# A change to a kernel

A Trainium2 kernel in Tile. Each change is traced through the code before it is run; then its result is given, and at the end why.

## The inputs

From the reference program:

~~~python
D_MODEL = 1024
BATCH = 1
SEQ = 2048
DEPTH = 1
DEC_BATCH = 8
DEC_SEQ = 8
PAST_LEN = 4096
PAGE_SIZE = 128
ATT_HEADS = 8
ATT_KV_HEADS = 2
ATT_GROUP = ATT_HEADS // ATT_KV_HEADS
ATT_HEAD_DIM = 64
ATT_WIDTH = ATT_HEADS * ATT_HEAD_DIM
KV_WIDTH = ATT_KV_HEADS * ATT_HEAD_DIM
WINDOW = 128
ATT_BLOCK = 128
ROPE_THETA = 10000.0
GLA_HEADS = 4
GLA_WIDTH = D_MODEL // 2
GLA_DV = GLA_WIDTH // GLA_HEADS
GLA_KEY_WIDTH = GLA_WIDTH // 2
GLA_DK = GLA_KEY_WIDTH // GLA_HEADS
GLA_GATE_RANK = 16
GLA_GATE_TAU = 16.0
GLA_CHUNK = 16
EPS = 1e-6
NEG = -1e30
IN_COLS = 2 * ATT_WIDTH + 2 * KV_WIDTH + 2 * GLA_KEY_WIDTH + 2 * GLA_WIDTH + GLA_GATE_RANK + 2 * D_MODEL
kernel_name = "hybrid_swa_sink_gla_parallel_adaln_step"
_drawn_inputs = setup_inputs
def setup_inputs(seed: int = 0) -> dict:
    key = jax.random.key(seed)
    ks = jax.random.split(key, 24)
    f32 = jnp.float32
    win = min(WINDOW, PAST_LEN)
    def nrm(k, shape, s=1.0):
        return jax.random.normal(k, shape, f32) * s
    return {
        'x_prompt': nrm(ks[0], (BATCH, SEQ, D_MODEL)),
        'x_sample': nrm(ks[1], (DEC_BATCH, DEC_SEQ, D_MODEL)),
        'cache_win_k': nrm(ks[2], (DEPTH, DEC_BATCH, win, ATT_KV_HEADS, ATT_HEAD_DIM)),
        'cache_win_v': nrm(ks[3], (DEPTH, DEC_BATCH, win, ATT_KV_HEADS, ATT_HEAD_DIM)),
        'state_gla': nrm(ks[4], (DEPTH, DEC_BATCH, GLA_HEADS, GLA_DK, GLA_DV)),
        'c_prompt': nrm(ks[5], (BATCH, D_MODEL)),
        'c_sample': nrm(ks[6], (DEC_BATCH, D_MODEL)),
        'norm_g': 1.0 + nrm(ks[7], (DEPTH, D_MODEL), 0.02),
        'w_ada': nrm(ks[8], (DEPTH, D_MODEL, 3 * D_MODEL), D_MODEL ** -0.5),
        'b_ada': nrm(ks[9], (DEPTH, 3 * D_MODEL), 0.02),
        'w_in': nrm(ks[10], (DEPTH, D_MODEL, IN_COLS), D_MODEL ** -0.5),
        'q_norm_g': 1.0 + nrm(ks[11], (DEPTH, ATT_HEAD_DIM), 0.02),
        'k_norm_g': 1.0 + nrm(ks[12], (DEPTH, ATT_HEAD_DIM), 0.02),
        'attn_sinks': nrm(ks[13], (DEPTH, ATT_HEADS), 0.5),
        'w_gla_gate': nrm(ks[14], (DEPTH, GLA_GATE_RANK, GLA_KEY_WIDTH), GLA_GATE_RANK ** -0.5),
        'b_gla_gate': nrm(ks[15], (DEPTH, GLA_KEY_WIDTH), 0.02),
        'gla_norm_g': 1.0 + nrm(ks[16], (DEPTH, GLA_DV), 0.02),
        'w_branch_att': nrm(ks[17], (DEPTH, ATT_WIDTH, D_MODEL), ATT_WIDTH ** -0.5),
        'w_branch_gla': nrm(ks[18], (DEPTH, GLA_WIDTH, D_MODEL), GLA_WIDTH ** -0.5),
        'w_out': nrm(ks[19], (DEPTH, D_MODEL, D_MODEL), D_MODEL ** -0.5),
    }
def setup_inputs(seed=0):
    import zlib
    import numpy as np
    out = dict(_drawn_inputs(seed))
    spreads = {}
    factors = {'q_norm_g': 200.0,
     'k_norm_g': 26.575,
     'attn_sinks': 200.0,
     'b_gla_gate': 4.985,
     'gla_norm_g': 61.586}
    for name, (base, spread) in spreads.items():
        noise = np.random.default_rng([zlib.crc32(name.encode()), seed]).standard_normal(out[name].shape)
        drawn = base * np.exp(spread * noise) if base else spread * noise
        out[name] = __import__('jax').numpy.asarray(drawn.astype(out[name].dtype))
    for name, factor in factors.items():
        out[name] = (out[name] * factor).astype(out[name].dtype)
    return out
~~~

## The kernel

This version passes the check below. Parts that the changes do not touch are left out, as marked.

~~~python
from contextlib import ExitStack
import numpy as np
import concourse.bass as bass
import concourse.tile as tile
from concourse import mybir
F32 = mybir.dt.float32
F32R = mybir.dt.float32r
I32 = mybir.dt.int32
AF = mybir.ActivationFunctionType
ALU = mybir.AluOpType
AX = mybir.AxisListType
PSUM = bass.MemoryType.PSUM
DRAM = bass.MemoryType.DRAM
P = 128
D = 1024
NC = 8
NPT = 16
ST = 64
EPS = 1e-6
NEG = -1e30
NQK = 640
NA1 = 784
def f(ap):
    return ap.bitcast(F32)
class K:
    def __init__(self, tc, ins, outs):
        self.tc = tc
        self.nc = tc.nc
        self.i = ins
        self.o = outs
def mm3(nc, out, lh, rh, first, last):
    (l0, l1), (r0, r1) = lh, rh
    nc.tensor.matmul(out, l0, r0, start=first, stop=False)
    nc.tensor.matmul(out, l0, r1, start=False, stop=False)
    nc.tensor.matmul(out, l1, r0, start=False, stop=last)
def prologue(k, cp):
    nc, I = k.nc, k.i
    k.cT = cp.tile([P, NC, 32], F32, tag="cT", name="cT")
    nc.sync.dma_start(k.cT, I["cT"])
    k.ident = cp.tile([P, P], F32, tag="ident", name="ident")
    nc.sync.dma_start(k.ident, I["ident"])
    k.bT = cp.tile([P, 2, NC], F32, tag="bT", name="bT")
    nc.sync.dma_start(k.bT, I["b_adaT"])
    k.sel9 = cp.tile([P, 9], F32, tag="sel9", name="sel9")
    nc.sync.dma_start(k.sel9, I["sel9"])
    k.ng = cp.tile([P, NC], F32, tag="ng", name="ng")
    nc.sync.dma_start(k.ng, I["norm_gT"])
    k.mhalf = cp.tile([P, 16], F32, tag="mhalf", name="mhalf")
    nc.gpsimd.memset(k.mhalf, -0.5)
    k.A = cp.tile([P, NC, 9], F32, tag="A", name="A")
    k.B = cp.tile([P, NC, 9], F32, tag="B", name="B")
    e = cp.tile([P, NC, 32], F32, tag="e", name="e")
# ... lines 53 to 56 left out
def c_rows(k, sp, pp, w, name):
    nc = k.nc
    n = int(np.prod(w[0].shape[1:]))
    ps = pp.tile([P, 512], F32, tag="pt", name=name)
    for d in range(NC):
        r = slice(d % 4 * 32, d % 4 * 32 + 32)
        nc.tensor.matmul(ps[r, :n], k.cT[:, d, :], w[d], start=(d < 4), stop=(d >= 4),
                         tile_position=(0, r.start), skip_group_check=True)
    m = sp.tile([P, 512], F32, tag="crows", name="s" + name, bufs=2)
    nc.vector.tensor_copy(m[:, :n], ps[:, :n])
    return m
def modulation(k, sp, pp, midway):
    nc = k.nc
    w = [sp.tile([P, NC, 2, P], F32, tag=f"wada{j}", name=f"wada{j}") for j in range(NC)]
    w1 = [sp.tile([P, NA1], F32, tag=f"w1_{j}", name=f"w1_{j}") for j in range(NC)]
    for j in range(NC):
        if j == NC // 2:
            midway()
        nc.sync.dma_start(w[j], k.i["w_ada"][j])
        nc.sync.dma_start(w1[j], k.i["w_a1"][:, j, :])
    m = [None] * NC
    for j in range(NC + 1):
        if j < NC:
            m[j] = c_rows(k, sp, pp, [w[j][:, d] for d in range(NC)], f"mod{j}")
        if j > 0:
            d = j - 1
            ps = pp.tile([P, 2, 9], F32, tag="pt", name=f"modT{d}")
            for u in range(2):
                nc.tensor.matmul(ps[:, u, :], m[d][:, u * P:(u + 1) * P], k.sel9, start=True, stop=True)
            nc.vector.tensor_scalar(k.B[:, d, :], ps[:, 0, :], k.bT[:, 0, d:d + 1], None, op0=ALU.add)
            nc.vector.tensor_scalar(k.A[:, d, :], ps[:, 1, :], k.bT[:, 1, d:d + 1], 1.0, op0=ALU.add, op1=ALU.add)
            nc.vector.tensor_scalar(k.A[:, d, :], k.A[:, d, :], k.ng[:, d:d + 1], None, op0=ALU.mult)
            yield d, w1[d]
def rstd_small(k, pool, ssq, T, n, name, tag):
    nc = k.nc
    w = ssq.shape[-1]
    r = pool.tile([P, w], F32, tag=tag, name=name, bufs=4)
    nc.gpsimd.tensor_scalar(r[:T], ssq[:T], 1.0 / n, EPS, op0=ALU.mult, op1=ALU.add)
    nc.gpsimd.tensor_tensor(r[:T], r[:T], k.mhalf[:T, :w], op=ALU.pow)
    return r
def phase_a1(k, cp, dp):
    tc, nc, I, O = k.tc, k.nc, k.i, k.o
    k.h_dram = {}
    k.oa_dram = {}
    with ExitStack() as es:
        wp = es.enter_context(tc.tile_pool(name="a1w", bufs=1))
        xp = es.enter_context(tc.tile_pool(name="a1x", bufs=2))
        ps_f = es.enter_context(tc.tile_pool(name="a1pf", bufs=1, space=PSUM))
        ps_d = es.enter_context(tc.tile_pool(name="a1pd", bufs=2, space=PSUM))
        ps_s = es.enter_context(tc.tile_pool(name="a1ps", bufs=2, space=PSUM))
        ps_o = es.enter_context(tc.tile_pool(name="a1po", bufs=1, space=PSUM))
        ps_t = es.enter_context(tc.tile_pool(name="a1pt", bufs=2, space=PSUM))
        whi = wp.tile([P, NC, NA1], F32R, tag="whi", name="whi")
        wlo = wp.tile([P, NC, NA1], F32R, tag="wlo", name="wlo")
        cw = es.enter_context(tc.tile_pool(name="a1c", bufs=1))
        ctx = {}
        def load(i):
            T = P if i < NPT else ST
            c = ctx[i] = {"T": T}
            c["x"] = xp.tile([P, D], F32, tag="x", name=f"x{i}", bufs=3)
            nc.sync.dma_start(c["x"][:T], I["x_prompt"][i * P:(i + 1) * P, :] if i < NPT else I["x_sample"])
        load(k.tiles[0])
        load(k.tiles[1])
        with tc.tile_pool(name="a1m", bufs=1) as mp:
            for d, w in modulation(k, mp, ps_t, lambda: load(k.tiles[2])):
                nc.scalar.copy(whi[:, d, :], w)
                nc.vector.tensor_tensor(wlo[:, d, :], w, f(whi[:, d, :]), op=ALU.subtract)
        sp = es.enter_context(tc.tile_pool(name="a1s", bufs=2, reuse_waits="tile"))
        trig = cw.tile([P, 17, 2, 64], F32, tag="trig", name="trig")
        nc.sync.dma_start(trig, I["trig"])
        gq = cw.tile([P, 2, 2, 64], F32, tag="gq", name="gq")
        nc.sync.dma_start(gq, I["qk_g"])
        ck = es.enter_context(tc.tile_pool(name="a1k", bufs=1))
        sink = ck.tile([P, 8], F32, tag="sink", name="sink")
        nc.sync.dma_start(sink, I["sinks"])
        nc.gpsimd.tensor_scalar(sink, sink, 8.0, None, op0=ALU.mult)
        band = ck.tile([P, 2, P], F32, tag="band", name="band")
        nc.sync.dma_start(band, I["band"])
        band2 = ck.tile([P, 2, P], F32, tag="band2", name="band2")
        nc.sync.dma_start(band2[:, 0, :], I["band"][:, 1, :])
        nc.sync.dma_start(band2[:, 1, :], I["band"][:, 0, :])
        kThi = ck.tile([P, 3, P], F32R, tag="kThi", name="kThi")
        kTlo = ck.tile([P, 3, P], F32R, tag="kTlo", name="kTlo")
        def front(i):
            c = ctx[i]
            T, x = c["T"], c["x"]
            early = i in k.tiles[:2]
            xn = xp.tile([P, D], F32, tag="xh", name=f"xn{i}", bufs=4)
            ssq = xp.tile([P, 1], F32, tag="ssq", name=f"ssq{i}")
            nc.scalar.activation(xn[:T], x[:T], AF.Square, accum_out=ssq[:T])
            rs = rstd_small(k, xp, ssq, T, D, f"rs{i}", "rs")
            nc.gpsimd.tensor_scalar(xn[:T], x[:T], rs[:T, 0:1], 1.0, op0=ALU.mult, op1=ALU.mult)
            h = xp.tile([P, NC, P], F32, tag="xh", name=f"h{i}", bufs=4)
            for g in range(2):
                pt = ps_f.tile([P, 4, P], F32, tag="pf", name=f"pt{i}_{g}")
                for j in range(4):
                    d = g * 4 + j
                    nc.tensor.transpose(pt[:, j, :T], xn[:T, d * P:(d + 1) * P], k.ident[:T, :T])
                if early:
                    nc.vector.tensor_copy(h[:, g * 4:g * 4 + 4, :], pt)
                elif i < NPT:
                    for j in range(4):
                        d = g * 4 + j
                        nc.scalar.activation(h[:, d, :], pt[:, j, :], AF.Identity,
                                             bias=k.B[:, d, 0:1], scale=k.A[:, d, 0:1])
                else:
                    hv = h[:, g * 4:g * 4 + 4, :T].rearrange("p d (b t) -> p d b t", b=8)
                    Ab = k.A[:, g * 4:g * 4 + 4, 1:9].unsqueeze(3).to_broadcast((P, 4, 8, 8))
                    Bb = k.B[:, g * 4:g * 4 + 4, 1:9].unsqueeze(3).to_broadcast((P, 4, 8, 8))
                    nc.vector.tensor_tensor(hv, pt[:, :, :T].rearrange("p d (b t) -> p d b t", b=8), Ab, op=ALU.mult)
                    nc.vector.tensor_tensor(hv, hv, Bb, op=ALU.add)
            hs = xp.tile([P, 2, NC, P], F32R, tag="hs", name=f"hs{i}")
            for d in range(NC if early else 1):
                ds = slice(d, d + 1) if early else slice(0, NC)
                if early:
                    nc.scalar.activation(h[:, d, :], h[:, d, :], AF.Identity, bias=k.B[:, d, 0:1], scale=k.A[:, d, 0:1])
                nc.vector.tensor_copy(hs[:, 0, ds, :T], h[:, ds, :T])
                nc.vector.tensor_tensor(hs[:, 1, ds, :T], h[:, ds, :T], f(hs[:, 0, ds, :T]), op=ALU.subtract)
            hd = dp.tile([P, 2, NC, T], F32R, tag=f"hd{i}", name=f"hd{i}")
            nc.sync.dma_start(f(hd), f(hs[:, :, :, :T]))
            k.h_dram[i] = hd
            c["hs"] = hs
        def dense(i):
            c = ctx[i]
            T, hs = c["T"], c["hs"]
            raw = sp.tile([P, NA1], F32, tag="raw", name=f"raw{i}", bufs=2)
            rg = ((0, 512), (512, NA1))
            early = k.tiles.index(i)
            pool, tag = (ps_s, "sc") if early == 1 else (ps_d, "pd")
            pd = [pool.tile([P, 512], F32, tag=tag, name=f"pd{i}_{lo}") for lo, _ in rg]
            steps = [(d, u) for u in range(2) for d in range(NC)]
            if early < 2:
                steps.sort()
            for d, u in steps:
                lo, hi = rg[u]
                for n, (a, b) in enumerate(((0, 0), (0, 1), (1, 0))):
                    nc.tensor.matmul(pd[u][:T, :hi - lo], hs[:, a, d, :T], (whi, wlo)[b][:, d, lo:hi],
                                     start=(d == 0 and n == 0), stop=(d == NC - 1 and n == 2))
            for u, (lo, hi) in enumerate(rg):
                nc.scalar.copy(raw[:T, lo:hi], pd[u][:T, :hi - lo])
            c["raw"] = raw
        def rope(i):
            c = ctx[i]
            T, raw = c["T"], c["raw"]
            sq = sp.tile([P, NQK], F32, tag="sq", name=f"sq{i}", bufs=1)
            nc.scalar.activation(sq[:T], raw[:T, 0:NQK], AF.Square)
            ss = sp.tile([P, 10], F32, tag="ss", name=f"ss{i}")
            nc.vector.reduce_sum(ss[:T], sq[:T].rearrange("p (h d) -> p h d", d=64), axis=AX.X)
            rq = rstd_small(k, sp, ss, T, 64, f"rq{i}", "rq")
            qk = raw[:, 0:NQK].rearrange("p (h d) -> p h d", d=64)
            n0 = 8 if i < NPT else 0
            nc.vector.tensor_tensor(qk[:T, n0:10], qk[:T, n0:10],
                                    rq[:T, n0:10].unsqueeze(2).to_broadcast((T, 10 - n0, 64)), op=ALU.mult)
            v = sp.tile([P, P], F32, tag="v", name=f"v{i}", bufs=6)
            nc.scalar.copy(v[:T], raw[:T, NQK:NQK + P])
            nc.scalar.copy(k.lr[:T, i, 0:16], raw[:T, NQK + P:NA1])
            tab = sp.tile([P, 2, 2, 64], F32, tag="tab", name=f"tab{i}")
            for u in range(2):
                nc.gpsimd.tensor_tensor(tab[:T, u], trig[:T, i], gq[:T, u], op=ALU.mult)
            r1 = sp.tile([P, 10, 64], F32, tag="r1", name=f"r1{i}")
            r2 = sp.tile([P, 10, 64], F32, tag="r2", name=f"r2{i}")
# ... lines 218 to 225 left out
            rq_ = sp.tile([P, 4, 2, 64], F32, tag="rq_", name=f"rq_{i}", bufs=3)
            rk = sp.tile([P, 2, 64], F32, tag="rk", name=f"rk{i}", bufs=3)
# ... lines 228 to 234 left out
        def split_t(i, c, pt, dst_hi, dst_lo, src):
            nc.scalar.copy(dst_hi, src)
            nc.vector.tensor_tensor(dst_lo, src, f(dst_hi), op=ALU.subtract)
        def softmax(i, sm, mx, n, sk, w, rq):
            nm = sp.tile([P, n], F32, tag="nm", name=f"nm{i}")
            es_ = sp.tile([P, n], F32, tag="es", name=f"es{i}")
            dn = sp.tile([P, n], F32, tag="dn", name=f"dn{i}")
            if rq is not None:
                nc.vector.tensor_tensor(mx, mx, rq, op=ALU.mult)
                rs = sp.tile([P, n], F32, tag="rs8", name=f"rs8{i}")
# ... lines 245 to 257 left out
        def attna(i):
# ... lines 259 to 261 left out
            pq = ps_s.tile([P, 4, P], F32, tag="sc", name=f"pq{i}")
            for j in range(4):
                nc.tensor.transpose(pq[:, j, :], q[:, j].rearrange("p a d -> p (a d)"), k.ident)
            qT = sp.tile([P, 2, 4, P], F32R, tag="qT", name=f"qT{i}")
            split_t(i, c, pq, qT[:, 0], qT[:, 1], pq)
            pk = ps_s.tile([P, 4, P], F32, tag="sc", name=f"pk{i}")
# ... lines 268 to 277 left out
            sm = sp.tile([P, 8, 2 * P], F32, tag="sm", name=f"sm{i}", bufs=3)
            mx = sp.tile([P, 8], F32, tag="mx", name=f"mx{i}")
            for g in range(2):
                scs = [ps_s.tile([P, 2, 2 * P], F32, tag="sc", name=f"sc{i}_{g}_{u}") for u in range(2)]
# ... lines 282 to 295 left out
        def attnb(i):
            c, cprev = ctx[i], ctx.get(i - 1)
            sm, order = c["sm"], c["order"]
            nk = len(order)
            po = ps_o.tile([P, 4, P], F32, tag="po", name=f"po{i}")
            pT = sp.tile([P, 2, 8, P], F32, tag="pT", name=f"pT{i}", bufs=1)
            for n, s in enumerate(order):
                for g in range(2):
                    pt = ps_t.tile([P, 4, P], F32, tag="pt", name=f"pp{i}_{n}_{g}")
                    for j in range(4):
                        nc.tensor.transpose(pt[:, j, :], sm[:, g * 4 + j, n * P:(n + 1) * P], k.ident)
                    (nc.scalar.copy if g else nc.vector.tensor_copy)(pT[:, n, g * 4:g * 4 + 4, :], pt)
            for n, s in enumerate(order):
                vv = (cprev if s == 0 else c)["v"]
                for kv in range(2):
                    nc.tensor.matmul(po[kv * 64:kv * 64 + 64], vv[:, kv * 64:kv * 64 + 64], pT[:, n, kv * 4:kv * 4 + 4, :],
                                     start=(n == 0), stop=(n == nk - 1), skip_group_check=True)
            oT = sp.tile([P, 4, P], F32, tag="oT", name=f"oT{i}")
            nc.scalar.copy(oT, po)
            od = dp.tile([P, 4, P], F32, tag=f"od{i}", name=f"od{i}")
            nc.sync.dma_start(od, oT)
            k.oa_dram[i] = od
        def attn_sample():
# ... lines 319 to 321 left out
            W = P + ST
# ... lines 323 to 327 left out
            pq = ps_t.tile([P, 4, P], F32, tag="pt", name="spq")
            for g in range(4):
                nc.tensor.transpose(pq[:, g, :T], q[:T, g].rearrange("p a d -> p (a d)"), k.ident[:T, :T])
            qT = sp.tile([P, 8, 4, 8], F32, tag="sqT", name="sqT", bufs=1)
            nc.scalar.copy(qT, pq[:, :, :T].rearrange("p g (b t) -> p b g t", b=8))
            kvc = sp.tile([P, 2, 8, P], F32, tag="sm", name="skvc", bufs=3)
# ... lines 334 to 336 left out
            msk = sp.tile([P, 2, W], F32, tag="smk", name="smk", bufs=1)
            nc.sync.dma_start(msk, I["smask"])
            ssk = sp.tile([P, 2, 2], F32, tag="ssk", name="ssk", bufs=1)
            nc.sync.dma_start(ssk, I["ssinks"])
            nc.gpsimd.tensor_scalar(ssk, ssk, 8.0, None, op0=ALU.mult)
            kT = sp.tile([P, 8, W], F32, tag="skT", name="skT", bufs=1)
            for g in range(2):
                pt = ps_t.tile([P, 4, P], F32, tag="pt", name=f"spk{g}")
# ... lines 345 to 347 left out
            pt = ps_t.tile([P, 4, P], F32, tag="pt", name="spkn")
            nc.tensor.transpose(pt[:, 0, :T], kk[:T].rearrange("p a d -> p (a d)"), k.ident[:T, :T])
            nc.vector.tensor_copy(kT[:, :, P:W], pt[:, 0:1, :T].to_broadcast((P, 8, T)))
            sm = sp.tile([P, 4, W], F32, tag="sm", name="ssm", bufs=3)
            mx = sp.tile([P, 4], F32, tag="mx", name="smx")
            for bg in range(2):
                for kv in range(2):
                    sc = ps_s.tile([P, 2, 2 * P], F32, tag="sc", name=f"ssc{bg}_{kv}")
# ... lines 356 to 367 left out
            pT = sp.tile([P, 2, 4, P], F32, tag="pT", name="spT", bufs=1)
            pt = ps_t.tile([P, 4, P], F32, tag="pt", name="spp0")
# ... lines 370 to 372 left out
            pt = ps_t.tile([P, 4, P], F32, tag="pt", name="spp1")
# ... lines 374 to 376 left out
            po = ps_o.tile([P, 4, P], F32, tag="po", name="spo")
            for kv in range(2):
                rows = slice(kv * 64, kv * 64 + 64)
                for bg in range(2):
                    pv = pT[:, :, bg * 2 + kv, :].rearrange("p s (b g t) -> p s b g t", b=4, g=4)
                    ov = po[rows, :, bg * 32:bg * 32 + 32].rearrange("p g (b t) -> p b g t", b=4)
                    nc.tensor.matmul(ov, v[:ST, rows], pv[:ST, 1], start=True, stop=False, skip_group_check=True)
                    for bl in range(4):
                        nc.tensor.matmul(ov[:, bl], vc[:, bg * 4 + bl, rows], pv[:, 0, bl],
                                         start=False, stop=(bl == 3), skip_group_check=True)
            oT = sp.tile([P, 4, ST], F32, tag="oT", name="soT")
            nc.scalar.copy(oT, po[:, :, :ST])
            od = dp.tile([P, 4, ST], F32, tag="od_s", name="od_s")
            nc.sync.dma_start(od, oT)
            k.oa_dram[i] = od
        def a(i):
            attna(i) if i < NPT else attn_sample()
        def b(i):
            if i < NPT:
                attnb(i)
        def gate(i):
            if i == k.tiles[0]:
                gate_rows(k, xp, sp, ps_t, dp)
        pipeline(k.tiles, ((front, 1), (a, 4), (b, 5), (load, 0), (rope, 3), (dense, 2), (gate, 5)), skip=(load, 3))
def pipeline(items, stages, skip=(None, 0)):
    for n in range(len(items) + max(lag for _, lag in stages)):
        for fn, lag in stages:
            if (skip[1] if fn is skip[0] else 0) <= n - lag < len(items):
                fn(items[n - lag])
def phase_a2(k, cp, dp):
    tc, nc, I, O = k.tc, k.nc, k.i, k.o
    k.og_dram = {}
    with ExitStack() as es:
        wp = es.enter_context(tc.tile_pool(name="a2w", bufs=1, reuse_waits="tile"))
        ps = lambda name, bufs: es.enter_context(tc.tile_pool(name=name, bufs=bufs, space=PSUM, reuse_waits="tile"))
        ps_z, ps_d, ps_e, ps_t, ps_o, ps_l = ps("a2pz", 1), ps("a2pd", 2), ps("a2pe", 1), ps("a2pt", 1), ps("a2po", 1), ps("a2pl", 2)
        whi = wp.tile([P, NC, 1024], F32R, tag="whi", name="w2hi")
        wlo = wp.tile([P, NC, 1024], F32R, tag="wlo", name="w2lo")
        wg = wp.tile([17, 256], F32, tag="wg", name="wg")
        nc.sync.dma_start(wg, I["w_gate"])
        gg = wp.tile([P, 1], F32, tag="gg", name="gg")
# ... lines 418 to 420 left out
        def consts(T, m0, key):
            g = G()
            g.ms = [m0 >> n for n in range(m0.bit_length())]
            g.L, g.T, g.H = len(g.ms), T, T // 2
            W = (g.L + 1) * T
            raw = mp.tile([P, W + T], F32, tag="mraw" + key, name="mraw" + key)
            nc.sync.dma_start(raw[:T], I["sum" + key])
            sm = wp.tile([P, W + T], F32R, tag="sum" + key, name="sum" + key)
            nc.scalar.copy(sm[:T], raw[:T])
            g.M, g.dec = sm[:, :W], sm[:, W:W + T]
            return g
        def buffers(g, key):
            T = g.T
            g.mask = cw.tile([P, g.L, g.H], I32, tag="mask" + key, name="mask" + key)
            nc.sync.dma_start(g.mask[:T], I["mask" + key])
            g.nb = 2 if T == P else 1
            g.AT, g.Q, g.QB = [], [], []
            for u in range(g.nb):
                at = cw.tile([P, 4, T], F32, tag=f"AT{key}{u}", name=f"AT{key}{u}")
                nc.gpsimd.memset(at, 0.0)
                q = cw.tile([P, 2, g.L, 2, g.H], F32, tag=f"Q{key}{u}", name=f"Q{key}{u}")
                nc.gpsimd.memset(q, 0.0)
                if T == P:
                    qb = cw.tile([P, 2, 2, T], F32, tag=f"QB{u}", name=f"QB{u}")
                    nc.gpsimd.memset(qb, 0.0)
                    g.QB.append(qb)
                g.AT.append(at)
                g.Q.append(q)
        with tc.tile_pool(name="a2m", bufs=1, reuse_waits="tile") as mp:
            gp, gs = consts(P, 64, "p"), consts(ST, 4, "s")
            for d in range(NC):
                w = mp.tile([P, 1024], F32, tag=f"w2_{d}", name=f"w2_{d}")
                nc.sync.dma_start(w, I["w_a2"][:, d, :])
                nc.scalar.copy(whi[:, d, :], w)
                nc.vector.tensor_tensor(wlo[:, d, :], w, f(whi[:, d, :]), op=ALU.subtract)
        cw = es.enter_context(tc.tile_pool(name="a2c", bufs=1, reuse_waits="tile"))
        buffers(gp, "p")
        buffers(gs, "s")
        sp = es.enter_context(tc.tile_pool(name="a2s", bufs=2, reuse_waits="tile"))
        st = {}
        ctx = {}
        def load(i):
            T = P if i < NPT else ST
            c = ctx[i] = {"T": T, "g": gp if i < NPT else gs}
            c["hs"] = sp.tile([P, 2, NC, P], F32R, tag="hs", name=f"g_hs{i}", bufs=3)
            nc.sync.dma_start(f(c["hs"][:, :, :, :T]), f(k.h_dram[i]))
        def decay(i):
            c = ctx[i]
            T = c["T"]
            pz = ps_z.tile([P, 512], F32, tag="z", name=f"g_lr{i}")
            nc.tensor.transpose(pz[:17, :T], k.lr[:T, i, :], k.ident[:T, :T])
            lrT = sp.tile([17, P], F32, tag="lrT", name=f"lrT{i}")
            nc.scalar.copy(lrT[:, :T], pz[:17, :T])
            pz = ps_z.tile([P, 512], F32, tag="z", name=f"g_z{i}")
            nc.tensor.matmul(pz[:T, :256], lrT[:, :T], wg, start=True, stop=True)
            az = sp.tile([P, 256], F32, tag="az", name=f"az{i}")
            nc.scalar.activation(az[:T], pz[:T, :256], AF.Abs)
            nc.scalar.activation(az[:T], az[:T], AF.Exp, scale=-1.0)
            nc.scalar.activation(az[:T], az[:T], AF.Ln, bias=1.0)
            nc.vector.scalar_tensor_tensor(az[:T], pz[:T, :256], 0.0, az[:T], op0=ALU.min, op1=ALU.subtract)
            la = sp.tile([P, 2, 256], F32R, tag="la", name=f"la{i}")
            nc.scalar.copy(la[:T, 0], az[:T])
            nc.vector.tensor_tensor(la[:T, 1], az[:T], f(la[:T, 0]), op=ALU.subtract)
            c["la"] = la
        def sums(i):
            c = ctx[i]
            T, g, la = c["T"], c["g"], c["la"]
            W = (g.L + 1) * T
            X = sp.tile([P, 2, 1024], F32, tag="X", name=f"X{i}", bufs=3)
            for j in range(2):
                for c0 in range(0, W, 512):
                    c1 = min(W, c0 + 512)
                    pe = ps_e.tile([P, 512], F32, tag="e", name=f"g_e{i}_{j}_{c0}")
                    for n in range(2):
                        nc.tensor.matmul(pe[:, :c1 - c0], la[:T, n, j * P:(j + 1) * P], g.M[:T, c0:c1],
                                         start=(n == 0), stop=(n == 1))
                    nc.scalar.activation(X[:, j, c0:c1], pe[:, :c1 - c0], AF.Exp)
            pe = ps_z.tile([P, 512], F32, tag="z", name=f"g_d{i}")
            for n in range(2):
                nc.tensor.matmul(pe[:T, :256], g.dec[:T], la[:T, n, :], start=(n == 0), stop=(n == 1))
            kd = sp.tile([P, 256], F32, tag="kd", name=f"kd{i}")
            nc.scalar.activation(kd[:T], pe[:T, :256], AF.Exp)
            c.update(X=X, kd=kd)
        def project(i):
            c = ctx[i]
            T, hs = c["T"], c["hs"]
            pd = [ps_d.tile([P, 512], F32, tag="pd", name=f"g_pd{i}_{u}") for u in range(2)]
            for u in range(2):
                for d in range(NC):
                    for n, (a, b) in enumerate(((0, 0), (0, 1), (1, 0))):
                        nc.tensor.matmul(pd[u][:T], hs[:, a, d, :T], (whi, wlo)[b][:, d, u * 512:u * 512 + 512],
                                         start=(d == 0 and n == 0), stop=(d == NC - 1 and n == 2))
            q = sp.tile([P, 256], F32, tag="q", name=f"g_q{i}")
            nc.scalar.activation(q[:T], pd[0][:T, 0:256], AF.Copy, scale=0.125)
            kk = sp.tile([P, 256], F32, tag="k", name=f"g_k{i}")
            nc.vector.tensor_copy(kk[:T], pd[0][:T, 256:512])
            v = sp.tile([P, 512], F32, tag="v", name=f"g_v{i}", bufs=3)
            nc.scalar.copy(v[:T], pd[1][:T])
            c.update(q=q, k=kk, v=v)
        def operands(i):
            c = ctx[i]
            T, g, q, kk, v, X, kd = c["T"], c["g"], c["q"], c["k"], c["v"], c["X"], c["kd"]
            L, H = g.L, g.H
            sl = L * T
            pt = ps_t.tile([P, 512], F32, tag="t", name=f"g_t{i}")
            for n, s in enumerate((q, kk)):
                for j in range(2):
                    c0 = (n * 2 + j) * P
                    nc.tensor.transpose(pt[:, c0:c0 + T], s[:T, j * P:(j + 1) * P], k.ident[:T, :T])
            qkT = sp.tile([P, 2, 2, P], F32, tag="qkT", name=f"qkT{i}")
            pt4 = pt.rearrange("p (a b c) -> p a b c", a=2, b=2)
            nc.vector.tensor_copy(qkT[:, 1, :, :T], pt4[:, 1, :, :T])
            nc.scalar.copy(qkT[:, 0, :, :T], pt4[:, 0, :, :T])
            Kl = sp.tile([P, 2, L, T], F32, tag="K" + ("p" if i < NPT else "s"), name=f"K{i}", bufs=g.nb)
            for j in range(2):
                nc.gpsimd.tensor_tensor(
                    Kl[:, j], qkT[:, 1, j:j + 1, :T].to_broadcast((P, L, T)),
                    X[:, j, 0:sl].rearrange("p (l t) -> p l t", l=L), op=ALU.mult)
            Q = g.Q[i % g.nb]
            right = lambda ap, m: ap.rearrange("p g (n s m) -> p g n s m", s=2, m=m)[:, :, :, 1, :]
            for l, m in enumerate(g.ms):
                for j in range(2):
                    r = slice(j * 64, j * 64 + 64)
                    nc.vector.tensor_tensor(
                        Q[r, :, l, j, :].rearrange("p g (n m) -> p g n m", m=m), right(qkT[r, 0, :, :T], m),
                        right(X[r, :, l * T:(l + 1) * T], m), op=ALU.mult)
            if i < NPT:
                qb = g.QB[i % g.nb]
                for j in range(2):
                    r = slice(j * 64, j * 64 + 64)
                    nc.vector.tensor_tensor(qb[r, :, j, :], qkT[r, 0], X[r, :, sl:sl + P], op=ALU.mult)
            nc.gpsimd.tensor_tensor(kd[:T], kd[:T], kk[:T], op=ALU.mult)
            dg = sp.tile([P, 4], F32, tag="dg", name=f"dg{i}")
            pr = sp.tile([P, 256], F32, tag="pr", name=f"pr{i}", bufs=1)
            nc.gpsimd.tensor_tensor(pr[:T], q[:T], kk[:T], op=ALU.mult)
            nc.vector.reduce_sum(dg[:T], pr[:T].rearrange("p (h d) -> p h d", h=4), axis=AX.X)
            dv = sp.tile([P, 4, P], F32, tag="dv", name=f"dv{i}")
            nc.gpsimd.tensor_tensor(dv[:T], v[:T].rearrange("p (h d) -> p h d", h=4),
                                    dg[:T].unsqueeze(2).to_broadcast((T, 4, P)), op=ALU.mult)
            c.update(Kl=Kl, Q=Q, qkT=qkT, dv=dv)
        def levels(i):
            c = ctx[i]
            T, g, Kl, Q = c["T"], c["g"], c["Kl"], c["Q"]
            L, H = g.L, g.H
            AT = c["AT"] = g.AT[i % g.nb]
            for l0 in range(0, L, 2):
                pl = ps_l.tile([P, 2, 4, 64], F32, tag="l", name=f"g_l{i}_{l0}")
                for l in range(l0, min(L, l0 + 2)):
                    for j in range(2):
                        nc.tensor.matmul(pl[:T, l - l0, 2 * j:2 * j + 2, :H], Kl[:, j, l, :], Q[:, j, l],
                                         start=True, stop=True)
                for l in range(l0, min(L, l0 + 2)):
                    m = g.ms[l]
                    n = H // m
                    nc.vector.copy_predicated(
                        AT[:T].rearrange("p h (n s m) -> p h n s m", s=2, m=m)[:, :, :, 1, :],
                        g.mask[:T, l, :].rearrange("p (n m) -> p n m", m=m).unsqueeze(1).to_broadcast((T, 4, n, m)),
                        pl[:T, l - l0, :, :H].rearrange("p h (n m) -> p h n m", m=m))
        def output(i):
            c = ctx[i]
            T, g, X, kd, v, AT, dv, qkT = c["T"], c["g"], c["X"], c["kd"], c["v"], c["AT"], c["dv"], c["qkT"]
            sl = g.L * T
            po = ps_o.tile([P, 4, P], F32, tag="o", name=f"g_o{i}")
            if i < NPT:
                first = i == k.tiles[0]
                qb = g.QB[i % g.nb]
                for h in range(4):
                    if not first:
                        nc.tensor.matmul(po[:, h, :], qb[:, h // 2, h % 2, :], st["S"][:, h // 2, :], start=True, stop=False)
                    nc.tensor.matmul(po[:, h, :], AT[:, h, :], v[:, h * P:(h + 1) * P], start=first, stop=True)
                pS = ps_t.tile([P, 2, P], F32, tag="t", name=f"g_s{i}")
                for h in range(4):
                    j, r = h // 2, slice(h % 2 * 64, h % 2 * 64 + 64)
                    nc.tensor.matmul(pS[r, j, :], kd[:, h * 64:h * 64 + 64], v[:, h * P:(h + 1) * P],
                                     start=True, stop=True, skip_group_check=True)
                S = sp.tile([P, 2, P], F32, tag="S", name=f"S{i}")
                if first:
                    nc.vector.tensor_copy(S, pS)
                else:
# ... lines 600 to 602 left out
                st["S"] = S
                if i == NPT - 1:
                    for j in range(2):
                        nc.sync.dma_start(O["pg"][2 * j:2 * j + 2].rearrange("h k v -> (h k) v"), S[:, j])
            else:
                S0 = sp.tile([P, 2, 8, P], F32, tag="X", name="S0", bufs=3)
                for j in range(2):
                    nc.sync.dma_start(S0[:, j], I["s0"][:, 2 * j:2 * j + 2].rearrange("b h k v -> (h k) b v"))
                qbs = []
                for j in range(2):
                    qb = sp.tile([P, 2, 8, 72], F32, tag="raw", name=f"sqb{j}", bufs=2)
                    nc.gpsimd.memset(qb, 0.0)
                    for hh in range(2):
                        r = slice(hh * 64, hh * 64 + 64)
                        nc.vector.tensor_tensor(qb[r, hh, :, 0:8], qkT[r, 0, j, :T].rearrange("p (b t) -> p b t", b=8),
                                                X[r, j, sl:sl + T].rearrange("p (b t) -> p b t", b=8), op=ALU.mult)
                    qbs.append(qb.rearrange("p h b t -> p h (b t)"))
                for h in range(4):
                    nc.tensor.matmul(po[:T, h, :], AT[:T, h, :], v[:T, h * P:(h + 1) * P], start=True, stop=False)
                    for b in range(8):
                        nc.tensor.matmul(po[:T, h, :], qbs[h // 2][:, h % 2, b * 64:b * 64 + 64], S0[:, h // 2, b, :],
                                         start=False, stop=(b == 7))
                bm = sp.tile([ST, 8], F32, tag="bm", name="bm", bufs=1)
                nc.sync.dma_start(bm, I["bmask"])
                km = sp.tile([ST, 8, 256], F32, tag="hs", name="km", bufs=3)
                nc.gpsimd.tensor_tensor(km, kd[:T].unsqueeze(1).to_broadcast((T, 8, 256)),
                                        bm.unsqueeze(2).to_broadcast((T, 8, 256)), op=ALU.mult)
                for b in range(8):
                    pS = ps_t.tile([P, 2, P], F32, tag="t", name=f"g_ss{b}")
                    for h in range(4):
                        j, r = h // 2, slice(h % 2 * 64, h % 2 * 64 + 64)
                        nc.tensor.matmul(pS[r, j, :], km[:, b, h * 64:h * 64 + 64], v[:T, h * P:(h + 1) * P],
                                         start=True, stop=True, skip_group_check=True)
                    for j in range(2):
                        c0 = sl + b * 8 + 7
                        nc.vector.scalar_tensor_tensor(S0[:, j, b], S0[:, j, b], X[:, j, c0:c0 + 1], pS[:, j],
                                                       op0=ALU.mult, op1=ALU.add)
                for j in range(2):
                    nc.sync.dma_start(O["sg"][:, 2 * j:2 * j + 2].rearrange("b h k v -> (h k) b v"), S0[:, j])
            nc.vector.tensor_tensor(dv[:T], po[:T], dv[:T], op=ALU.add)
            sq = sp.tile([P, P], F32, tag="sq", name=f"g_sq{i}", bufs=1)
            ss = sp.tile([P, 4], F32, tag="ss", name=f"g_ssq{i}")
# ... lines 645 to 649 left out
        def store(i):
            c = ctx[i]
            T, dv = c["T"], c["dv"]
            pt = ps_t.tile([P, 4, P], F32, tag="t", name=f"g_ot{i}")
            for h in range(4):
                nc.tensor.transpose(pt[:, h, :T], dv[:T, h], k.ident[:T, :T])
            oT = sp.tile([P, 4, P], F32, tag="oT", name=f"g_oT{i}", bufs=1)
            nc.scalar.activation(oT[:, :, :T], pt[:, :, :T], AF.Copy, scale=gg[:, 0:1])
            od = dp.tile([P, 4, T], F32, tag=f"og{i}", name=f"og{i}")
            nc.sync.dma_start(od, oT[:, :, :T])
            k.og_dram[i] = od
        pipeline(k.tiles, ((store, 5), (output, 4), (levels, 3), (operands, 2), (load, 0), (decay, 1), (sums, 1), (project, 1)))
def phase_de(k, cp, dp, blocks):
    tc, nc, I, O = k.tc, k.nc, k.i, k.o
    with ExitStack() as es:
        bp = es.enter_context(tc.tile_pool(name="deb", bufs=1))
        wp = es.enter_context(tc.tile_pool(name="dew", bufs=2))
        sp = es.enter_context(tc.tile_pool(name="des", bufs=2))
        pp = es.enter_context(tc.tile_pool(name="dep", bufs=8, space=PSUM))
        NB = 576
        gates = {}
        for key, r0, r1 in (("p", 0, P), ("s", P, 192)):
            gates[key] = bp.tile([r1 - r0, D], F32, tag="gate" + key, name="gate" + key)
            nc.sync.dma_start(gates[key], k.gates[r0:r1, :])
        def unit(name, src):
            raw = wp.tile([P, NC, 256], F32, tag="raw", name="r" + name)
            nc.sync.dma_start(raw, src)
            hi = wp.tile([P, NC, 256], F32R, tag="hi", name="h" + name)
            lo = wp.tile([P, NC, 256], F32R, tag="lo", name="l" + name)
            nc.scalar.copy(hi, raw)
            nc.gpsimd.tensor_tensor(lo, raw, f(hi), op=ALU.subtract)
            return hi, lo
        for bi, tl in enumerate(blocks):
            sizes = [P if t < NPT else ST for t in tl]
            N = sum(sizes)
# ... lines 685 to 687 left out
            h = bp.tile([P, 2, NC, NB], F32R, tag="h", name=f"d_h{bi}")
            o = bp.tile([P, 2, NC, NB], F32R, tag="o", name=f"d_o{bi}")
            m = bp.tile([P, 2, NC, NB], F32R, tag="m", name=f"d_m{bi}")
# ... lines 691 to 693 left out
            def product(name, w, cs, rows, x, xr):
                ps = [pp.tile([P, 512], F32, tag="ps", name=f"{name}_{u}") for u in range(ns)]
                for n0, r in enumerate(rows):
                    for n, (a, b) in enumerate(((0, 0), (0, 1), (1, 0))):
                        for u, (s0, s1) in enumerate(spl):
                            nc.tensor.matmul(ps[u][:, :s1 - s0], w[a][:, r, cs:cs + P], x[:, b, xr[n0], s0:s1],
                                             start=(n0 == 0 and n == 0), stop=(n0 == len(rows) - 1 and n == 2))
                return ps
            def split(dst, c, s0, s1, src):
                nc.scalar.copy(dst[:, 0, c, s0:s1], src)
                nc.vector.tensor_tensor(dst[:, 1, c, s0:s1], src, f(dst[:, 0, c, s0:s1]), op=ALU.subtract)
            R8 = list(range(8))
            for zu in range(4):
                w = unit(f"z{bi}_{zu}", I["w_z"][zu])
                for c in range(2):
                    zc = zu * 2 + c
                    od = k.oa_dram if zc < 4 else k.og_dram
                    orw = sp.tile([P, NB], F32, tag="orw", name=f"orw{bi}_{zc}", bufs=3)
# ... lines 712 to 714 left out
                    for u, (s0, s1) in enumerate(spl):
                        n = s1 - s0
                        sg = sp.tile([P, 512], F32, tag="sg", name=f"sg{bi}_{zc}_{u}")
# ... lines 718 to 721 left out
            for dj2 in range(4):
                wm = [unit(f"m{bi}_{dj2 * 2 + c}", I["w_m"][dj2 * 2 + c]) for c in range(1)]
                for c in range(2):
# ... lines 725 to 730 left out
                    for src, dst, nm in ((pa, sa, "sa"), (pg, sg, "sgg")):
                        for u, (s0, s1) in enumerate(spl):
                            t = sp.tile([P, 512], F32, tag=nm, name=f"{nm}{bi}_{dj}_{u}")
# ... lines 734 to 745 left out
            for e in range(4):
                w = unit(f"e{bi}_{e}", I["w_o"][e])
                cs = slice(e * 256, e * 256 + 256)
                for t, o0, T in zip(tl, offs, sizes):
                    src = I["x_prompt"][t * P:(t + 1) * P, cs] if t < NPT else I["x_sample"][:, cs]
                    dst = O["yp"][t * P:(t + 1) * P, cs] if t < NPT else O["ys"][:, cs]
                    x = sp.tile([P, 256], F32, tag="x", name=f"d_x{t}_{e}", bufs=3)
                    nc.sync.dma_start(x[:T], src)
                    ps = pp.tile([P, 512], F32, tag="ps", name=f"e{t}_{e}")
# ... lines 755 to 759 left out
                    y = sp.tile([P, 256], F32, tag="y", name=f"d_y{t}_{e}", bufs=3)
# ... lines 761 to 763 left out
def gate_rows(k, xp, sp, pp, dp):
    tc, nc, I = k.tc, k.nc, k.i
    k.gates = dp.tile([192, D], F32, tag="gates", name="gates")
    sel = sp.tile([P, 192], F32, tag="sel", name="sel", bufs=1)
    nc.sync.dma_start(sel, I["sel"])
    for n in range(2):
        cs = slice(n * 512, n * 512 + 512)
        w = []
        for g in range(4):
            t = xp.tile([P, 2, 512], F32, tag="x", name=f"wgt{n}_{g}", bufs=3)
            nc.sync.dma_start(t, I["w_adag"][n, g])
            w += [t[:, 0], t[:, 1]]
        m = c_rows(k, sp, pp, w, f"gate{n}")
        nc.sync.dma_start(m[9:10, :], I["b_gate"][:, cs])
        for c0, c1 in ((0, P), (P, 192)):
            pg = pp.tile([P, 512], F32, tag="pt", name=f"gb{n}_{c0}")
            nc.tensor.matmul(pg[:c1 - c0], sel[:, c0:c1], m, start=True, stop=True)
            gt = sp.tile([P, 512], F32, tag="oT", name=f"gate{n}_{c0}")
            nc.scalar.copy(gt[:c1 - c0], pg[:c1 - c0])
            nc.sync.dma_start(k.gates[c0:c1, cs], gt[:c1 - c0])
def build(tc, ins, outs, tiles=None, hook=None, phases="123"):
    k = K(tc, ins, outs)
    nc = tc.nc
    k.tiles = tiles if tiles is not None else list(range(NPT + 1))
    with ExitStack() as es:
        cp = es.enter_context(tc.tile_pool(name="cp", bufs=1))
        dp = es.enter_context(tc.tile_pool(name="dp", bufs=1, space=DRAM))
        k.lr = cp.tile([P, 17, 17], F32, tag="lr", name="lr")
# ... lines 792 to 797 left out
        if "3" in phases:
            nb = min(4, len(k.tiles))
            bl = [k.tiles[j:j + 4] for j in range(0, len(k.tiles) // 4 * 4, 4)]
            rest = k.tiles[len(k.tiles) // 4 * 4:]
            if rest:
                bl[-1] = bl[-1] + rest
# ... lines 804 to 806 left out
INV_FREQ = [
# ... lines 808 to 903 left out
OUTS = {
# ... lines 905 to 907 left out
def kernel(**inputs):
# ... lines 909 to 912 left out
    ins = {n: nc.dram_tensor("in_" + n, a.shape, mybir.dt.from_np(a.dtype), kind="ExternalInput").ap()
           for n, a in arrays.items()}
    outs = {n: nc.dram_tensor("out_" + n, s, F32, kind="ExternalOutput").ap() for n, s in OUTS.items()}
# ... lines 916 to 925 left out
~~~

## The check

Each version is built for the chip and then run in the instruction-level simulator with its race detector on. The run must end, and the outputs must be finite and agree with the reference within bounds. A version can fail by a data race, a semaphore race, a deadlock, NaN or inf, wrong values, a read of memory that it has not written, or a refusal by the build. The simulator fills memory that was never written with NaN and refuses most reads of bytes that still belong to an earlier tile. Tile gives a tile its slot at its first write; tiles of one tag take their slots in the order in which the code first writes them, while other ready work may be reordered; a deadlock over slots is found when the kernel is built.

## Change 1, to the kernel above

~~~diff
--- before.py
+++ after.py
@@ -20,6 +20,7 @@
 NEG = -1e30
 NQK = 640
 NA1 = 784
+SAMPLE_AT = 8
 def f(ap):
     return ap.bitcast(F32)
 class K:
@@ -115,10 +116,10 @@
             c = ctx[i] = {"T": T}
             c["x"] = xp.tile([P, D], F32, tag="x", name=f"x{i}", bufs=3)
             nc.sync.dma_start(c["x"][:T], I["x_prompt"][i * P:(i + 1) * P, :] if i < NPT else I["x_sample"])
-        load(k.tiles[0])
-        load(k.tiles[1])
+        load(k.order[0])
+        load(k.order[1])
         with tc.tile_pool(name="a1m", bufs=1) as mp:
-            for d, w in modulation(k, mp, ps_t, lambda: load(k.tiles[2])):
+            for d, w in modulation(k, mp, ps_t, lambda: load(k.order[2])):
                 nc.scalar.copy(whi[:, d, :], w)
                 nc.vector.tensor_tensor(wlo[:, d, :], w, f(whi[:, d, :]), op=ALU.subtract)
         sp = es.enter_context(tc.tile_pool(name="a1s", bufs=2, reuse_waits="tile"))
@@ -140,7 +141,7 @@
         def front(i):
             c = ctx[i]
             T, x = c["T"], c["x"]
-            early = i in k.tiles[:2]
+            early = i in k.order[:2]
             xn = xp.tile([P, D], F32, tag="xh", name=f"xn{i}", bufs=4)
             ssq = xp.tile([P, 1], F32, tag="ssq", name=f"ssq{i}")
             nc.scalar.activation(xn[:T], x[:T], AF.Square, accum_out=ssq[:T])
@@ -179,9 +180,9 @@
         def dense(i):
             c = ctx[i]
             T, hs = c["T"], c["hs"]
-            raw = sp.tile([P, NA1], F32, tag="raw", name=f"raw{i}", bufs=2)
+            raw = xp.tile([P, NA1], F32, tag="raw", name=f"raw{i}", bufs=2)
             rg = ((0, 512), (512, NA1))
-            early = k.tiles.index(i)
+            early = k.order.index(i)
             pool, tag = (ps_s, "sc") if early == 1 else (ps_d, "pd")
             pd = [pool.tile([P, 512], F32, tag=tag, name=f"pd{i}_{lo}") for lo, _ in rg]
             steps = [(d, u) for u in range(2) for d in range(NC)]
@@ -395,9 +396,9 @@
             if i < NPT:
                 attnb(i)
         def gate(i):
-            if i == k.tiles[0]:
+            if i == k.order[0]:
                 gate_rows(k, xp, sp, ps_t, dp)
-        pipeline(k.tiles, ((front, 1), (a, 4), (b, 5), (load, 0), (rope, 3), (dense, 2), (gate, 5)), skip=(load, 3))
+        pipeline(k.order, ((front, 1), (a, 4), (b, 5), (load, 0), (rope, 3), (dense, 2), (gate, 5)), skip=(load, 3))
 def pipeline(items, stages, skip=(None, 0)):
     for n in range(len(items) + max(lag for _, lag in stages)):
         for fn, lag in stages:
@@ -423,7 +424,7 @@
             g.ms = [m0 >> n for n in range(m0.bit_length())]
             g.L, g.T, g.H = len(g.ms), T, T // 2
             W = (g.L + 1) * T
-            raw = mp.tile([P, W + T], F32, tag="mraw" + key, name="mraw" + key)
+            raw = hp.tile([P, 2, NC, P], F32, tag="hs", name="mraw" + key, bufs=3).rearrange("p a b c -> p (a b c)")[:, :W + T]
             nc.sync.dma_start(raw[:T], I["sum" + key])
             sm = wp.tile([P, W + T], F32R, tag="sum" + key, name="sum" + key)
             nc.scalar.copy(sm[:T], raw[:T])
@@ -446,13 +447,14 @@
                     g.QB.append(qb)
                 g.AT.append(at)
                 g.Q.append(q)
-        with tc.tile_pool(name="a2m", bufs=1, reuse_waits="tile") as mp:
-            gp, gs = consts(P, 64, "p"), consts(ST, 4, "s")
-            for d in range(NC):
-                w = mp.tile([P, 1024], F32, tag=f"w2_{d}", name=f"w2_{d}")
-                nc.sync.dma_start(w, I["w_a2"][:, d, :])
-                nc.scalar.copy(whi[:, d, :], w)
-                nc.vector.tensor_tensor(wlo[:, d, :], w, f(whi[:, d, :]), op=ALU.subtract)
+        hp = es.enter_context(tc.tile_pool(name="a2h", bufs=2, reuse_waits="tile"))
+        gp, gs = consts(P, 64, "p"), consts(ST, 4, "s")
+        for d in range(0, NC, 2):
+            w = hp.tile([P, 2, 1024], F32, tag="hs", name=f"w2_{d}", bufs=3)
+            nc.sync.dma_start(w, I["w_a2"][:, d:d + 2, :])
+            for n in range(2):
+                nc.scalar.copy(whi[:, d + n, :], w[:, n])
+                nc.vector.tensor_tensor(wlo[:, d + n, :], w[:, n], f(whi[:, d + n, :]), op=ALU.subtract)
         cw = es.enter_context(tc.tile_pool(name="a2c", bufs=1, reuse_waits="tile"))
         buffers(gp, "p")
         buffers(gs, "s")
@@ -462,23 +464,23 @@
         def load(i):
             T = P if i < NPT else ST
             c = ctx[i] = {"T": T, "g": gp if i < NPT else gs}
-            c["hs"] = sp.tile([P, 2, NC, P], F32R, tag="hs", name=f"g_hs{i}", bufs=3)
+            c["hs"] = hp.tile([P, 2, NC, P], F32R, tag="hs", name=f"g_hs{i}", bufs=3)
             nc.sync.dma_start(f(c["hs"][:, :, :, :T]), f(k.h_dram[i]))
         def decay(i):
             c = ctx[i]
             T = c["T"]
             pz = ps_z.tile([P, 512], F32, tag="z", name=f"g_lr{i}")
             nc.tensor.transpose(pz[:17, :T], k.lr[:T, i, :], k.ident[:T, :T])
-            lrT = sp.tile([17, P], F32, tag="lrT", name=f"lrT{i}")
+            lrT = hp.tile([17, P], F32, tag="lrT", name=f"lrT{i}")
             nc.scalar.copy(lrT[:, :T], pz[:17, :T])
             pz = ps_z.tile([P, 512], F32, tag="z", name=f"g_z{i}")
             nc.tensor.matmul(pz[:T, :256], lrT[:, :T], wg, start=True, stop=True)
-            az = sp.tile([P, 256], F32, tag="az", name=f"az{i}")
+            az = hp.tile([P, 256], F32, tag="az", name=f"az{i}")
             nc.scalar.activation(az[:T], pz[:T, :256], AF.Abs)
             nc.scalar.activation(az[:T], az[:T], AF.Exp, scale=-1.0)
             nc.scalar.activation(az[:T], az[:T], AF.Ln, bias=1.0)
             nc.vector.scalar_tensor_tensor(az[:T], pz[:T, :256], 0.0, az[:T], op0=ALU.min, op1=ALU.subtract)
-            la = sp.tile([P, 2, 256], F32R, tag="la", name=f"la{i}")
+            la = hp.tile([P, 2, 256], F32R, tag="la", name=f"la{i}")
             nc.scalar.copy(la[:T, 0], az[:T])
             nc.vector.tensor_tensor(la[:T, 1], az[:T], f(la[:T, 0]), op=ALU.subtract)
             c["la"] = la
@@ -510,11 +512,11 @@
                     for n, (a, b) in enumerate(((0, 0), (0, 1), (1, 0))):
                         nc.tensor.matmul(pd[u][:T], hs[:, a, d, :T], (whi, wlo)[b][:, d, u * 512:u * 512 + 512],
                                          start=(d == 0 and n == 0), stop=(d == NC - 1 and n == 2))
-            q = sp.tile([P, 256], F32, tag="q", name=f"g_q{i}")
+            q = hp.tile([P, 256], F32, tag="q", name=f"g_q{i}")
             nc.scalar.activation(q[:T], pd[0][:T, 0:256], AF.Copy, scale=0.125)
-            kk = sp.tile([P, 256], F32, tag="k", name=f"g_k{i}")
+            kk = hp.tile([P, 256], F32, tag="k", name=f"g_k{i}")
             nc.vector.tensor_copy(kk[:T], pd[0][:T, 256:512])
-            v = sp.tile([P, 512], F32, tag="v", name=f"g_v{i}", bufs=3)
+            v = hp.tile([P, 512], F32, tag="v", name=f"g_v{i}", bufs=3)
             nc.scalar.copy(v[:T], pd[1][:T])
             c.update(q=q, k=kk, v=v)
         def operands(i):
@@ -582,7 +584,7 @@
             sl = g.L * T
             po = ps_o.tile([P, 4, P], F32, tag="o", name=f"g_o{i}")
             if i < NPT:
-                first = i == k.tiles[0]
+                first = i == k.order[0]
                 qb = g.QB[i % g.nb]
                 for h in range(4):
                     if not first:
@@ -610,7 +612,7 @@
                     nc.sync.dma_start(S0[:, j], I["s0"][:, 2 * j:2 * j + 2].rearrange("b h k v -> (h k) b v"))
                 qbs = []
                 for j in range(2):
-                    qb = sp.tile([P, 2, 8, 72], F32, tag="raw", name=f"sqb{j}", bufs=2)
+                    qb = sp.tile([P, 2, 8, 72], F32, tag="sqb", name=f"sqb{j}", bufs=1)
                     nc.gpsimd.memset(qb, 0.0)
                     for hh in range(2):
                         r = slice(hh * 64, hh * 64 + 64)
@@ -624,7 +626,7 @@
                                          start=False, stop=(b == 7))
                 bm = sp.tile([ST, 8], F32, tag="bm", name="bm", bufs=1)
                 nc.sync.dma_start(bm, I["bmask"])
-                km = sp.tile([ST, 8, 256], F32, tag="hs", name="km", bufs=3)
+                km = hp.tile([ST, 8, 256], F32, tag="hs", name="km", bufs=3)
                 nc.gpsimd.tensor_tensor(km, kd[:T].unsqueeze(1).to_broadcast((T, 8, 256)),
                                         bm.unsqueeze(2).to_broadcast((T, 8, 256)), op=ALU.mult)
                 for b in range(8):
@@ -658,7 +660,7 @@
             od = dp.tile([P, 4, T], F32, tag=f"og{i}", name=f"og{i}")
             nc.sync.dma_start(od, oT[:, :, :T])
             k.og_dram[i] = od
-        pipeline(k.tiles, ((store, 5), (output, 4), (levels, 3), (operands, 2), (load, 0), (decay, 1), (sums, 1), (project, 1)))
+        pipeline(k.order, ((store, 5), (output, 4), (levels, 3), (operands, 2), (load, 0), (decay, 1), (sums, 1), (project, 1)))
 def phase_de(k, cp, dp, blocks):
     tc, nc, I, O = k.tc, k.nc, k.i, k.o
     with ExitStack() as es:
@@ -785,6 +787,9 @@
     k = K(tc, ins, outs)
     nc = tc.nc
     k.tiles = tiles if tiles is not None else list(range(NPT + 1))
+    k.order = [i for i in k.tiles if i < NPT]
+    if NPT in k.tiles:
+        k.order.insert(min(SAMPLE_AT, len(k.order)), NPT)
     with ExitStack() as es:
         cp = es.enter_context(tc.tile_pool(name="cp", bufs=1))
         dp = es.enter_context(tc.tile_pool(name="dp", bufs=1, space=DRAM))
~~~

### Trace

1. The hunks, in the diff's order.
 - `SAMPLE_AT = 8` and, in `build`, `k.order`: prompt tiles 0..15 with tile 16 inserted at position 8, giving 0..7, 16, 8..15.
 - `phase_a1`: the two loads, the `midway` load, `early`, `index`, `gate` and `pipeline` follow `k.order`.
 - `dense`: `raw` moves from pool `sp` to pool `xp`, tag `raw`, 2 slots.
 - `consts`: `mraw` becomes a view of an 8192-byte tile of tag `hs` in a new pool `hp`.
 - The `a2m` pool goes. `w2_d` is loaded in pairs into tag `hs`, 3 slots.
 - `hs`, `lrT`, `az`, `la`, `q`, `k`, `v`, `km` move from `sp` to `hp`.
 - `sqb` takes its own tag with `bufs=1`.
 - `first` and the `phase_a2` pipeline follow `k.order`.

2. `k.order`: who sets it before it is read? It is set in `build` right after `k.tiles`, before the pools open. `phase_de` is not edited; the printed block list still uses `k.tiles`, and reads `k.h_dram`, `k.oa_dram` and `k.og_dram` by tile number. Each of these is filled for all 17 tiles, so the processing order does not matter there.

3. First trips of `phase_a1`. Positions 0, 1, 2 are still tiles 0, 1, 2, so the early loads and `skip=(load, 3)` name the same tiles. Position 8 is tile 16 and `load` takes the `x_sample` branch by `i < NPT`. `early` is false for it, so `front` uses the `[:T]` path with T = 64.

4. Does prompt tile 8 still find its predecessor? `cprev = ctx.get(i - 1)` is `ctx[7]`, by number. `v7` comes from `rope` at trip 10 and `attnb(8)` (position 9) runs at trip 14. By trip 13 the tag `v` has seen positions 7, 8, 9 and 10: four tiles in six slots. The indices into `kThi` are left out in `attna`, so nothing is concluded about them.

5. Tag `sm` of `phase_a1`, 3 slots. At trip 12 `a` runs `attn_sample`, which takes `skvc` and `ssm`, while position 7's `sm` waits for `attnb(7)` later in that trip. That is three tiles. Before the change, trip 20 had the same arrangement with tile 15. `spT` and `spo` come before tile 7's `pT` and `po`, and no printed line of theirs reads tile 7's work. No cycle appears.

6. Space in `phase_a1` while `a1m` is open, in bytes. `a1m`: 8 x 8192 + 8 x 3136 + 2 x 2048 = 94720. `xp`: 12288 + 16384 + 16384 + 192 + the new 6272 = 51520. `whi` and `wlo`: 50176. `cp`, printed tiles: 4544. If `a1c` is counted in full: 9728. The sum is 210688. The Trainium skill's SBUF page gives about 208 KiB usable, 212992. It fits by about 2,100 bytes, as far as printed tiles go. After `a1m` closes, `raw` has only moved from one open pool to another.

7. `mraw`: is the view large enough? 2 x 8 x 128 = 2048 elements; W + T is 8 x 128 + 128 = 1152 for `p` and 4 x 64 + 64 = 320 for `s`. The DMA fills `raw[:T]` and the copy reads `raw[:T]`, the same columns. `hp` is assigned before `consts` is called, so the closure finds it.

8. Weight pairs: d = 0, 2, 4, 6; `w` is 2 x 1024 x 4 = 8192 bytes, and `I["w_a2"][:, d:d + 2, :]` matches it. `whi[:, d + n, :]` covers 0..7. Every tile of tag `hs` is 8192 bytes per partition.

9. Tag `hs` with `km` in mid-stream. `output` of position 8 runs at trip 12, after `load` of position 11 and before `load` of position 12. Position 10's `hs` is last read by `project` at trip 11. So `km` can get a slot, and its matmuls release it.

10. `sqb` with `bufs=1`: can `sqb1` ever get the slot? Its memset waits for the matmuls of h = 0, 1 that read `qbs[0]`. Those need `AT`, `v`, `sqb0` and `S0`, never `sqb1`, and precede h = 2 on TensorE. This tag alone makes no cycle, provided that `S0` arrives.

11. Does `S0` arrive? It is `sp.tile([P, 2, 8, P], F32, tag="X", name="S0", bufs=3)`, sharing three slots with `X = sp.tile([P, 2, 1024], F32, tag="X", name=f"X{i}", bufs=3)`. Stage order in a trip: `store` 5, `output` 4, `levels` 3, `operands` 2, `load` 0, `decay`, `sums`, `project` 1.
 - Trip 9: `sums` writes X16 (position 8).
 - Trip 10: X8 (position 9).
 - Trip 11: X9 (position 10).
 - Trip 12: `output(16)` starts and its DMA writes `S0`; only later in the trip does `sums` write X10.
 The tag's write order is therefore X16, X8, X9, S0, X10. `S0` needs one of X16, X8, X9 to be released first.

12. Can X16 be released? It is read by the `sqb` product, and then by `scalar_tensor_tensor(S0[:, j, b], S0[:, j, b], X[:, j, c0:c0 + 1], pS[:, j]`, which reads X16 and `S0` together. So the last read of X16 waits for `S0`, and `S0` cannot take that slot.

13. Can X8 or X9 be released? `operands` reads them and can run. `output` also unpacks X; in the prompt branch the update of `S` for a tile that is not first is left out (the lines after `else:`). The printed facts are that `kd` and `v` give the chunk's own contribution in `pS`, and that the decay of the carried state by channel is held in X, used this way by the sample branch. Unless the old state goes undecayed, that branch reads X8 and X9. That is an inference of high weight, not a printed line.

14. Could `output(8)` then overtake `output(16)`? Its `po` is of tag `o` in `ps_o`, opened with one bank, after the sample's `po`, whose matmuls read `S0`. Its `pS` is of tag `t` in `ps_t`, also one slot, after `g_ss0..7`, which are drained only by the instruction that reads `S0`. Both slots are taken in code order, so the state update of tile 8 waits for `S0`. X9 is behind it through the `S` chain. The circle is `S0` → slot of X8 → `output(8)` → `pS` slot → `g_ss0` drained → `S0`.

15. Why did the last position not do this? There the sample is position 16 and `output(16)` runs at trip 20, when no `sums` follows X16. The two tiles before it, X14 and X15, are read by outputs 14 and 15, which come earlier in the code. Two slots were free for `S0`; at position 8 none is.

16. Remaining places. `Q`, `QB` and `AT` alternate by `i % g.nb`, and tiles 7 and 8 still differ in parity; the sample has its own set. `st["S"]` passes from tile 7 to tile 8 untouched by the sample branch. `v` in three slots has v16, v8, v9 before `output(16)` and no extra tile.

17. Weighing: the slot circle on tag `X` holds on every schedule once the prompt state update reads X, and is met when the kernel is built, before any value is computed. The remaining doubt lies in the left-out lines of `output`. The forecast is a deadlock over the slots of tag `X`, with `S0` as the fourth live tile in three slots.

Verdict before the run: it deadlocks (chance of passing: 7 in 100).

### Result

The version deadlocked.

~~~text
DeadlockException: Deadlock detected!
Tile sqb1_6211 (needed by I-6212, InstMemset from kernel.py::616) is waiting for a slot of tag 'sqb' of pool 'a2s' (bufs=1); all of that tag's slots are held by sqb0_6207.
Tile S0_6204 (needed by I-6205, InstDMACopy from kernel.py::612) is waiting for a slot of tag 'X' of pool 'a2s' (bufs=3); all of that tag's slots are held by X16_5762, X8_5937, X9_6116.
Tile dv9_6384 (needed by I-6385, InstTensorTensor from kernel.py::560) is waiting for a slot of tag 'dv' of pool 'a2s' (bufs=2); all of that tag's slots are held by dv16_5919, dv8_6098.
Tile g_ss1_6262 (needed by I-6263, InstMatmult from kernel.py::636) is waiting for a slot of tag 't' of pool 'a2pt' (bufs=1); all of that tag's slots are held by g_ss0_6255.
Tile g_e10_0_512_6407 (needed by I-6408, InstMatmult from kernel.py::497) is waiting for a slot of tag 'e' of pool 'a2pe' (bufs=1); all of that tag's slots are held by g_e10_0_0_6403.
Tile kd10_6422 (needed by I-6423, InstActivation from kernel.py::504) is waiting for a slot of tag 'kd' of pool 'a2s' (bufs=2); all of that tag's slots are held by kd8_5957, kd9_6136.
Tile g_o8_6489 (needed by I-6490, InstMatmult from kernel.py::591) is waiting for a slot of tag 'o' of pool 'a2po' (bufs=1); all of that tag's slots are held by g_o16_6203.
Tile g_lr11_6581 (needed by I-6582, InstMatmult from kernel.py::473) is waiting for a slot of tag 'z' of pool 'a2pz' (bufs=1); all of that tag's slots are held by g_d10_6419.
Tile g_v10_6478 (needed by I-6479, InstTensorCopy from kernel.py::520) is waiting for a slot of tag 'v' of pool 'a2h' (bufs=3); all of that tag's slots are held by g_v16_5830, g_v8_6013, g_v9_6192.
Tile g_hs13_6772 (needed by I-6773, InstDMACopy from kernel.py::468) is waiting for a slot of tag 'hs' of pool 'a2h' (bufs=3); all of that tag's slots are held by g_hs11_6386, g_hs12_6579, km_6253.
[cut]
~~~

## Trying a fix

Steps 11 to 14 found it: S0_6204, for the DMA at line 612, waits on tag X, held by X16_5762, X8_5937, X9_6116. The change's position 8 brings it. The repair needs an 8192-byte slot free of that circle; tag hs supplies it without extra space.

~~~diff
--- before.py
+++ after.py
@@ -608,5 +608,5 @@
                         nc.sync.dma_start(O["pg"][2 * j:2 * j + 2].rearrange("h k v -> (h k) v"), S[:, j])
             else:
-                S0 = sp.tile([P, 2, 8, P], F32, tag="X", name="S0", bufs=3)
+                S0 = hp.tile([P, 2, 8, P], F32, tag="hs", name="S0", bufs=3)
                 for j in range(2):
                     nc.sync.dma_start(S0[:, j], I["s0"][:, 2 * j:2 * j + 2].rearrange("b h k v -> (h k) b v"))
~~~

Tag hs is written in the order of tiles 16, 8, 9, 10, S0, km, 11. Projects 16, 8 and 9 free three slots without needing output(16), so S0 and km fit beside tile 10. X10 then follows the release of X16. No bytes are added, where a separate 8192-byte tag would strain the space. The risks are left-out lines and a later fault hidden in either phase; most counts favour a pass. Chance of passing: 86 in 100.

The patched version passed the check.

The pass confirms that `S0` finds a slot of tag `hs` beside `km`, and that `sqb` with `bufs=1` makes no cycle. It does not show which left-out line holds X8, and the patched version was not run on a chip. The patch cures the fault and keeps the change. A fourth slot for `X` would take 8192 bytes more, which do not fit in `phase_a2`; it was not run.

## Why change 1 failed

The rule is Tile's: a tile waits until a slot of its tag is free, and tiles of one tag are first written in code order. When all slots are held, a borrower therefore needs one of the holders to have readers that do not wait for the borrower. Before the change, the sample's place at the end protected the line: outputs 14 and 15 precede `output(16)`, and no `sums` follows it.

On a chip. The build stops while the instructions are being ordered, so no program exists and nothing reaches a chip.

The trace in hindsight. The forecast of a deadlock was right, by the right cause; steps 11, 12 and 14 decided it.

Step 13 is false for X9: "`operands` reads them and can run". `operands(9)` runs in trip 12 after `output(16)`, and its `g_t9` uses tag `t`, one slot, behind `g_ss0` to `g_ss7`. X9 is therefore stuck by printed lines alone. For X8 the words hold, since `operands(8)` comes in trip 11.

Step 13's inference about X8 rested on left-out lines; the result shows X8 held, though not by which reader. Step 9 is confirmed: `km` holds an `hs` slot. Step 10 is confirmed by the patched version, which leaves `sqb` with one slot and passes. The recounted bytes of step 6 (210688, about 2,100 spare) and widths of step 7 agree.

To carry over. When a pipeline item changes its place, list, for each tag that its special branch borrows, the tiles first written before the borrowed one, and check that a slot comes free for each borrowed tile without waiting for that tile, following the one-slot PSUM tags too.
